# A change to a kernel

A Trainium2 kernel in Tile. Each change is traced through the code before it is run; then its result is given, and at the end why.

## The inputs

From the reference program:

~~~python
D_MODEL = 1024
BATCH = 1
SEQ = 1024
DEPTH = 2
A_HEADS = 4
A_DK = 128
A_DV = 128
A_KD = A_HEADS * A_DK
A_WIDTH = A_HEADS * A_DV
A_CHUNK = 64
B_Q_HEADS = 8
B_KV_HEADS = 2
B_HEAD_DIM = 64
B_WIDTH = B_Q_HEADS * B_HEAD_DIM
B_KV_WIDTH = B_KV_HEADS * B_HEAD_DIM
WINDOW = 128
ROPE_DIM = B_HEAD_DIM // 4
ROPE_THETA = 500000.0
AB_IN_WIDTH = 2 * A_KD + 2 * A_WIDTH + B_WIDTH + 2 * B_KV_WIDTH
AB_OUT_WIDTH = A_WIDTH + B_WIDTH
POOL_WINDOWS = (2, 4, 8, 16)
POOL_GROUPS = 4
POOL_GROUP = D_MODEL // POOL_GROUPS
D_FF = 2816
CONV_WIDTH = 3
N_EVEN = (DEPTH + 1) // 2
N_ODD = DEPTH // 2
ALPHA = (2.0 * DEPTH) ** 0.25
BETA = (8.0 * DEPTH) ** -0.25
LN_EPS = 1e-5
RMS_EPS = 1e-6
kernel_name = "hybrid_hgrn2_swa_pool_convffn_deepnorm"
F32 = jnp.float32
_drawn_inputs = setup_inputs
def setup_inputs(seed: int = 0) -> dict:
    key = jax.random.key(seed)
    ks = jax.random.split(key, 20)
    n = jax.random.normal
    D = D_MODEL
    x = n(ks[0], (BATCH, SEQ, D), F32)
    c = n(ks[1], (BATCH, D), F32)
    offs = jax.random.randint(ks[2], (BATCH, 1), 0, 4096, dtype=jnp.int32)
    positions = offs + jnp.arange(SEQ, dtype=jnp.int32)[None, :]
    ada_w = n(ks[3], (DEPTH, D, 6 * D), F32) * D ** -0.5
    ada_b = 0.02 * n(ks[4], (DEPTH, 6 * D), F32)
    ln_g = 1.0 + 0.02 * n(ks[5], (DEPTH, 2, D), F32)
    ln_b = 0.02 * n(ks[6], (DEPTH, 2, D), F32)
    ab_w_in = n(ks[7], (N_EVEN, D, AB_IN_WIDTH), F32) * D ** -0.5
    ab_w_out = n(ks[8], (N_EVEN, AB_OUT_WIDTH, D), F32) * (AB_OUT_WIDTH ** -0.5 * BETA)
    hgrn_lb_raw = 0.5 * n(ks[9], (N_EVEN, A_KD), F32)
    hgrn_norm_g = 1.0 + 0.02 * n(ks[10], (N_EVEN, A_DV), F32)
    attn_sinks = 0.5 * n(ks[11], (N_EVEN, B_Q_HEADS), F32)
    pool_w = n(ks[12], (N_ODD, POOL_GROUPS, POOL_GROUP, POOL_GROUP), F32) * (POOL_GROUP ** -0.5 * BETA)
    pool_scale = 1.0 + 0.02 * n(ks[13], (N_ODD, D), F32)
    ffn_w_up = n(ks[14], (DEPTH, D, 2 * D_FF), F32) * D ** -0.5
    ffn_conv_w = n(ks[15], (DEPTH, CONV_WIDTH, D_FF), F32) * CONV_WIDTH ** -0.5
    ffn_conv_b = 0.02 * n(ks[16], (DEPTH, D_FF), F32)
    ffn_w_down = n(ks[17], (DEPTH, D_FF, D), F32) * (D_FF ** -0.5 * BETA)
    return {"x": x, "c": c, "positions": positions, "ada_w": ada_w, "ada_b": ada_b,
            "ln_g": ln_g, "ln_b": ln_b, "ab_w_in": ab_w_in, "ab_w_out": ab_w_out,
            "hgrn_lb_raw": hgrn_lb_raw, "hgrn_norm_g": hgrn_norm_g, "attn_sinks": attn_sinks,
            "pool_w": pool_w, "pool_scale": pool_scale, "ffn_w_up": ffn_w_up,
            "ffn_conv_w": ffn_conv_w, "ffn_conv_b": ffn_conv_b, "ffn_w_down": ffn_w_down}
def setup_inputs(seed=0):
    import zlib
    import numpy as np
    out = dict(_drawn_inputs(seed))
    spreads = {}
    factors = {'ada_b': 2.831,
     'hgrn_norm_g': 25.859,
     'attn_sinks': 34.689,
     'pool_scale': 23.691,
     'ffn_conv_b': 8.0}
    for name, (base, spread) in spreads.items():
        noise = np.random.default_rng([zlib.crc32(name.encode()), seed]).standard_normal(out[name].shape)
        drawn = base * np.exp(spread * noise) if base else spread * noise
        out[name] = __import__('jax').numpy.asarray(drawn.astype(out[name].dtype))
    for name, factor in factors.items():
        out[name] = (out[name] * factor).astype(out[name].dtype)
    return out
~~~

## The kernel

This version passes the check below. Parts that the changes do not touch are left out, as marked.

~~~python
from contextlib import ExitStack
import numpy as np
import concourse.bass as bass
import concourse.tile as tile
from concourse import mybir
from concourse._compat import with_exitstack
F32 = mybir.dt.float32
F32R = mybir.dt.float32r
I32 = mybir.dt.int32
U8 = mybir.dt.uint8
AF = mybir.ActivationFunctionType
ALU = mybir.AluOpType
PSUM = bass.MemoryType.PSUM
P = 128
D = 1024
T = 1024
NH = 2
HT = T // NH
NT = HT // P
KT = D // P
FF = 2816
FT = FF // P
CHUNKS = ((0, 8), (8, 8), (16, 6))
HK = KT // 2
FP = FT // 2
DEPTH = 2
ALPHA = (2.0 * DEPTH) ** 0.25
LN_EPS = 1e-5
RMS_EPS = 1e-6
LEVELS = (1, 2, 4, 8, 16, 32, 64)
NEG = -1.0e30
TWO_PI = 2.0 * np.pi
INV_2PI = float(np.float32(1.0 / TWO_PI))
MAGIC = 12582912.0
C1 = 6.28125
C2 = float(np.float32(np.float16(TWO_PI - C1)))
C3 = float(np.float32(TWO_PI - C1 - C2))
PI_F = 3.1415925
T2_BUFS = 19
E2_BUFS = 6
B4_BUFS = 10
A4_BUFS = 16
R_SWA = 1
R_HEAD = 0.9
R_NP = 3
WS_BUFS = 4
WH_BUFS = 4
AHEAD = 2
KEEP = 5
PIN = 1
EARLY = (16, 22)
EARLY_CONV = (0, 12)
FILL = 0.65
HEADS_Q = (0, 4, 1, 5, 2, 6, 3, 7)
@with_exitstack
def trunk(ctx: ExitStack, tc: tile.TileContext, a: dict, out: bass.AP):
    nc = tc.nc
    V, S, PE = nc.vector, nc.scalar, nc.tensor
    cp = ctx.enter_context(tc.tile_pool(name="cp", bufs=1))
    wp = ctx.enter_context(tc.tile_pool(name="wp", bufs=1))
    hp = ctx.enter_context(tc.tile_pool(name="hp", bufs=A4_BUFS))
    dp = ctx.enter_context(tc.tile_pool(name="dp", bufs=1, space=bass.MemoryType.DRAM))
    tp = ctx.enter_context(tc.tile_pool(name="tp", bufs=1))
    sp = ctx.enter_context(tc.tile_pool(name="sp", bufs=1))
    pm = ctx.enter_context(tc.tile_pool(name="pm", bufs=4, space=PSUM))
    pa = ctx.enter_context(tc.tile_pool(name="pa", bufs=4, space=PSUM))
    def t2(name, w=HT):
        return tp.tile([P, HT + 16], F32, tag="t2", name=name, bufs=T2_BUFS)[:, :w]
    def e2(name):
        return tp.tile([P, HT], F32, tag="e2", name=name, bufs=E2_BUFS)
    def b4(name):
        return tp.tile([P, 1024], F32, tag="b4", name=name, bufs=B4_BUFS)
    def sm(shape, name, bufs=4, dt=F32):
        return sp.tile(shape, dt, tag=name, name=name, bufs=bufs)
    def mm(name):
        return pm.tile([P, 512], F32, tag="mm", name=name)
    def ax(name):
        return pa.tile([P, 512], F32, tag="ax", name=name)
    def col(t, i):
        return t[:, i : i + 1]
    active = []
    def start(gen, rate):
        active.append([gen, rate, 0])
        return gen
    def tick():
        for item in list(active):
            item[2] += item[1]
            while item[2] >= 1:
                item[2] -= 1
                with ExitStack() as order:
                    for i in behind:
                        order.enter_context(tc.issue_after(i.ins))
                    over = next(item[0], active) is active
                if over:
                    active.remove(item)
                    break
    def finish(gen=None, keep=0):
        if gen is not None:
            for _ in gen:
                pass
            active[:] = [x for x in active if x[0] is not gen]
        else:
            while len(active) > keep:
                for _ in active.pop(0)[0]:
                    pass
    def load(name, shape, dt=F32, src=None):
        t = cp.tile(shape, dt, tag=name, name=name)
        nc.sync.dma_start(t, a[name] if src is None else src)
        return t
    cb = load("c", [P, D], src=a["c"].broadcast_to([P, D]))
    S.activation(cb, cb, AF.Silu)
    adab = load("ada_bT", [P, 96])
    mean_f = t2("mean_f", P)
    V.memset(mean_f, 1.0 / D)
    mean_w = cp.tile([P, P], F32R, tag="mean_w", name="mean_w")
    S.copy(mean_w, mean_f)
    mean_c = mean_w[:, 0:1].bitcast(F32)
    mods = {
        (l, ch): cp.tile([P, KT], F32, tag=f"mod{l}{ch}", name=f"mod{l}{ch}")
        for l in range(DEPTH)
        for ch in range(6)
    }
    done = set()
    def ada_tile(l, ch, k):
        w = wp.tile([P, 1024], F32, tag="ws", name="adast", bufs=WS_BUFS)
        nc.sync.dma_start(w, a["ada_wT"][l, ch * KT + k])
        V.tensor_tensor_reduce(
            out=w, in0=w, in1=cb, scale=1.0, scalar=0.0, op0=ALU.mult, op1=ALU.add,
            accum_out=col(mods[l, ch], k),
        )
    def ada_bias(l, ch, k0=0, k1=KT):
        m = mods[l, ch][:, k0:k1]
        c0 = l * 48 + ch * KT
        V.tensor_tensor(m, m, adab[:, c0 + k0 : c0 + k1], ALU.add)
    def ada_iter():
        for l, ch in ((0, 2), (0, 4), (0, 3), (0, 5), (1, 1), (1, 0), (1, 2), (1, 4), (1, 3), (1, 5)):
            for k in range(KT):
                ada_tile(l, ch, k)
                if k == KT - 1:
                    ada_bias(l, ch)
                    done.add((l, ch))
                yield
    filler = ada_iter()
    pace = [FILL, 0]
    def fill():
        pace[1] += pace[0]
        while pace[1] >= 1:
            pace[1] -= 1
            next(filler, None)
    def need(*keys):
        while not all(k in done for k in keys):
            next(filler)
    def wgran(src, n=1024, hl=None):
        st = wp.tile([P, 1024], F32, tag="ws", name="wst", bufs=WS_BUFS)
        nc.sync.dma_start(st[:, :n], src)
        return parts(st, n, hl)
    def again(src, key, n, hl):
        if hl is None:
            t = wp.tile([P, 2, 1024], F32R, tag="wh", name="whl", bufs=WH_BUFS)
            hl = (t[:, 0, :], t[:, 1, :])
        nc.sync.dma_start(hl[1][:, :n].bitcast(F32), wlo[key])
        st = wp.tile([P, 1024], F32, tag="ws", name="wst", bufs=WS_BUFS)
        nc.sync.dma_start(st[:, :n], src)
        S.copy(hl[0][:, :n], st[:, :n])
        return hl
    wlo = {}
    def parts(st, n=1024, hl=None):
        if hl is None:
            t = wp.tile([P, 2, 1024], F32R, tag="wh", name="whl", bufs=WH_BUFS)
            hl = (t[:, 0, :], t[:, 1, :])
        made[:] = split(hl[0][:, :n], hl[1][:, :n], st[:, :n])
        return hl
    made = []
    behind = []
    worder = []
    for hf in range(NH):
        if hf:
            worder += [("w_tok", g, i) for i in range(2) for g in range(3)]
        for hd in range(4):
            if hf or hd:
                worder += [("w_feat", 2 * hd), ("w_feat", 2 * hd + 1)]
            worder += [("w_tok", 3 + hd, 0), ("w_tok", 3 + hd, 1)]
    for hf in range(NH):
        worder += [("w_out", j) for j in range(KT)]
    for l in range(DEPTH):
        worder += [("w_up", l, i) for i in range(EARLY[l])]
        worder += [("late", l, i) for i in range(EARLY[l])]
        worder += [("pair", l, i) for i in range(EARLY[l], FT)]
        for hf in range(NH):
            final = (l, hf) == (DEPTH - 1, NH - 1)
            for g in range(KT // 2):
                for c0, n in CHUNKS[:2] if final else CHUNKS:
                    worder += [("w_dn", l, hf, j, c0, n) for j in (2 * g, 2 * g + 1)]
            if final:
                worder += [("w_dn", l, hf, j, *CHUNKS[2]) for j in range(KT)]
    fetched = []
    splits = {}
    def stage(src):
        st = wp.tile([P, 1024], F32, tag="ws", name="wst", bufs=WS_BUFS)
        nc.sync.dma_start(st, src)
        return st
    def pair_weights(l, i, whole):
        wa, wb = stage(a["w_up"][l, i]), stage(a["w_up"][l, FT + i])
        a11, a12, a21, a22 = wa[:, :512], wa[:, 512:], wb[:, :512], wb[:, 512:]
        ga = parts(wa) if whole else None
        f = wp.tile([P, 1024], F32, tag="ws", name="wsum", bufs=WS_BUFS)
        V.tensor_tensor(f[:, :512], a21, a22, ALU.add)
        V.tensor_tensor(f[:, 512:], f[:, :512], a11, ALU.subtract)
        s4 = t2("s4")
        V.tensor_tensor(s4, a12, f[:, 512:], ALU.subtract)
        V.tensor_tensor(a21, a11, a21, ALU.subtract)
        gf = parts(f)
        gb = parts(wb)
        t = b4("gs").bitcast(F32R)
        gs = parts(s4, 512, (t[:, :512], t[:, 512:]))
        half = lambda g, i: tuple(x[:, i * 512 : (i + 1) * 512] for x in g)
        g = {"s1": half(gf, 0), "s2": half(gf, 1), "s3": half(gb, 0), "a22": half(gb, 1), "s4": gs}
        if whole:
            g |= {"a11": half(ga, 0), "a12": half(ga, 1)}
        return g
    def fetch():
        if worder:
            key = worder.pop(0)
            if key[0] == "w_dn":
                _, l, hf, j, c0, n = key
                hl = None
                if (l, hf, c0 + n) == (DEPTH - 1, NH - 1, FT) and j < KEEP:
                    hl = a4("wkeep"), a4("wkeep")
                src = a["w_dn"][l, j][:, c0 * P : (c0 + n) * P]
                if hf == 0:
                    w = wgran(src, n * P)
                    wlo[l, j, c0] = dram(f"wl{l}{j}{c0}", n * P)
                    nc.sync.dma_start(wlo[l, j, c0], w[1][:, : n * P].bitcast(F32))
                else:
                    w = again(src, (l, j, c0), n * P, hl)
                fetched.append((key, w))
            elif key[0] in ("pair", "late"):
                fetched.append((key, pair_weights(*key[1:], key[0] == "pair")))
            else:
                fetched.append((key, wgran(a[key[0]][key[1:]])))
                if key[0] == "w_up":
                    splits[key] = list(made)
    def weight(*key, ahead=AHEAD):
        while len(fetched) < ahead + 1 and worder:
            fetch()
        k, w = fetched.pop(0)
        assert k == key, (k, key)
        return w
    def split(hi, lo, src):
        return S.copy(hi, src), V.tensor_tensor(lo, src, hi.bitcast(F32), ALU.subtract)
    PASSES = ((0, 0), (0, 1), (1, 0))
    def gemm(ps, w, act, nk):
        n = nk * len(PASSES)
        i = 0
        for k in range(nk):
            for wi, hi in PASSES:
                PE.matmul(ps, w[wi][:, k * P : (k + 1) * P], act(k, hi), start=i == 0, stop=i == n - 1)
                i += 1
            if k == (nk + 2) // 3 - 1 or k == (2 * nk + 2) // 3 - 1:
                tick()
        fill()
    def rsqrt(v, n, name):
        y = sm([P, NT], name + "y")[:, :n]
        t = sm([P, NT], name + "t")[:, :n]
        V.tensor_scalar(y.bitcast(I32), v.bitcast(I32), 1, None, ALU.logical_shift_right)
        V.tensor_scalar(y.bitcast(I32), y.bitcast(I32), -1.0, float(0x5F3759DF), ALU.mult, ALU.add)
        for _ in range(3):
            V.scalar_tensor_tensor(t, y, -0.5, y, ALU.mult, ALU.mult)
            V.tensor_tensor(t, t, v, ALU.mult)
            V.scalar_tensor_tensor(y, t, 1.5, y, ALU.add, ALU.mult)
        return y
# ... lines 272 to 316 left out
    def ln_vecs(i, l, sc, sh):
        g, b = lng[:, i * KT : (i + 1) * KT], lnb[:, i * KT : (i + 1) * KT]
        q = [cp.tile([P, KT], F32, tag=f"v{i}{z}", name=f"v{i}{z}") for z in range(4)]
        o = cp.tile([P, KT], F32, tag=f"v{i}o", name=f"v{i}o")
        V.tensor_scalar(o, mods[l, sc], 1.0, None, ALU.add)
        V.tensor_tensor(q[0], g, o, ALU.mult)
        V.tensor_tensor(q[1], b, o, ALU.mult)
        V.tensor_tensor(q[1], q[1], mods[l, sh], ALU.add)
        V.tensor_scalar(q[2], g, ALPHA, None, ALU.mult)
        V.tensor_scalar(q[3], b, ALPHA, None, ALU.mult)
        return q
    def modulate(n, j, sv, tv, hl, act=False, keep=None):
        hf = t2("hf")
        S.activation(hl[j][:, 0, :], n, AF.Identity, bias=col(tv, j), scale=col(sv, j))
        if act:
            S.activation(hf, n, AF.Identity, bias=col(tv, j), scale=col(sv, j))
        else:
            V.tensor_scalar(hf, n, col(sv, j), col(tv, j), ALU.mult, ALU.add)
        V.tensor_tensor(hl[j][:, 1, :], hf, hl[j][:, 0, :].bitcast(F32), ALU.subtract)
        if keep is not None:
            (nc.scalar if act else nc.sync).dma_start(keep, hf)
    def a4(name):
        return hp.tile([P, 1024], F32R, tag="a4", name=name)
    def two(t):
        return t.rearrange("p (two t) -> p two t", two=2)
    def hl8(name):
        return [two(a4(f"{name}_{j}")) for j in range(KT)]
    s0 = cp.tile([P, KT], F32, tag="s0", name="s0")
    t0 = mods[0, 0]
    h0 = [hl8("h0_0"), None]
    def load_h0(hf):
        for k in range(KT):
            x = t2("x0")
            nc.sync.dma_start(x, a["xT"][hf, k])
            modulate(x, k, s0, t0, h0[hf])
            yield
    def first_h0():
        for k in range(KT):
            for ch in (1, 0):
                ada_tile(0, ch, k)
                ada_bias(0, ch, k, k + 1)
            V.tensor_scalar(col(s0, k), col(mods[0, 1], k), 1.0, None, ALU.add)
            x = t2("x0")
            nc.sync.dma_start(x, a["xT"][0, k])
            modulate(x, k, s0, t0, h0[0], act=k > 0)
            yield
    def tok_products(ps, w, h, k, t, first, last):
        for pi, (wi, hi) in enumerate(PASSES):
            PE.matmul(
                ps[t // 2][:, (t % 2) * 256 : (t % 2 + 1) * 256],
                h[k][:, hi, t * P : (t + 1) * P],
                w[wi][:, (k % 4) * 256 : (k % 4 + 1) * 256],
                start=first and pi == 0 and t % 2 == 0,
                stop=last and pi == 2 and t % 2 == 1,
            )
    def swa_tiles(hf):
        z = [b4(f"z{g}_{hf}").rearrange("p (t c) -> p t c", t=NT) for g in range(3)]
        ps = [[mm("zt"), mm("zt")], [mm("zt"), ax("zt")], [ax("zt"), ax("zt")]]
        return z, ps
    def swa_copy(z, ps):
        for g in (0, 2, 1):
            for t in range(0, NT, 2):
                put = V.tensor_copy if t else S.copy
                put(z[g][:, t : t + 2, :], ps[g][t // 2].rearrange("p (t c) -> p t c", t=2))
    def swa_in(hf):
        z, ps = swa_tiles(hf)
        w = None
        for k in range(KT):
            if k % 4 == 0:
                w = [weight("w_tok", g, k // 4) for g in range(3)]
            for g in range(3):
                for t in range(NT):
# ... lines 389 to 429 left out
    def head_in(hd, hf, pf=None):
        h = h0[hf]
        act = lambda k, hi: h[k][:, hi, :]
        if pf is None:
            ps = mm("af")
            gemm(ps, weight("w_feat", 2 * hd), act, KT)
        else:
            ps = pf[0]
# ... lines 438 to 443 left out
        if pf is None:
            ps = mm("aq")
            gemm(ps, weight("w_feat", 2 * hd + 1), act, KT)
        else:
            ps = pf[1]
# ... lines 449 to 451 left out
        tick()
        w = [weight("w_tok", 3 + hd, i) for i in range(2)]
        z = b4(f"zh{hd}_{hf}").rearrange("p (t c) -> p t c", t=NT)
        for t in range(0, NT, 2):
# ... lines 456 to 481 left out
    icnt = cp.tile([P, 4, 16], F32, tag="icnt", name="icnt")
    nc.sync.dma_start(icnt, a["icnt"].broadcast_to([P, 4, 16]))
    lmask = cp.tile([P, 7 * 256], U8, tag="lmask", name="lmask")
    for i in range(2):
        st = wp.tile([P, 1024], F32, tag="ws", name="lmst", bufs=WS_BUFS)
# ... lines 487 to 491 left out
    nsink = cp.tile([P, 8], F32, tag="nsink", name="nsink")
    V.tensor_scalar(nsink, sink, -1.0, None, ALU.mult)
    raw = load("lb_raw", [P, 4])
    lb = cp.tile([P, 4], F32, tag="lb", name="lb")
    omlb = cp.tile([P, 4], F32, tag="omlb", name="omlb")
    lbr = cp.tile([P, 4], F32, tag="lbr", name="lbr")
# ... lines 498 to 504 left out
    posf = cp.tile([P, 8], F32, tag="posf", name="posf")
    V.tensor_copy(posf, posi)
    freq = load("freq", [P, 8], src=a["freq"].broadcast_to([P, 8]))
    ang = cp.tile([P, 8, 8], F32, tag="ang", name="ang")
    kk = cp.tile([P, 8, 8], F32, tag="kk", name="kk")
    sin = cp.tile([P, 8, 8], F32, tag="sin", name="sin")
    cos = cp.tile([P, 8, 8], F32, tag="cos", name="cos")
# ... lines 512 to 519 left out
    for cst in (C1, C2, C3):
        V.scalar_tensor_tensor(ang, kk, -cst, ang, ALU.mult, ALU.add)
    V.tensor_scalar(ang, ang, PI_F, -PI_F, ALU.min, ALU.max)
    S.activation(sin, ang, AF.Sin)
    V.tensor_scalar(kk, ang, -1.0, None, ALU.mult)
# ... lines 525 to 546 left out
    def mixer_swa(z, hf):
# ... lines 548 to 564 left out
        def queries(t):
            qp = ax("qp")
            for j in range(4):
                PE.transpose(qp[:, j * P : (j + 1) * P], z[j // 2][:, t, (j % 2) * P : (j % 2 + 1) * P], ident)
            qT = t2("qT")
            S.copy(qT, qp)
            return qT
        def scores(t, qT):
# ... lines 573 to 582 left out
            for jj in range(0, 4, 2):
# ... lines 584 to 607 left out
                yield
            V.scalar_tensor_tensor(ngm, mxs, -1.0, nsink, ALU.mult, ALU.min)
            V.tensor_tensor(es, sink, ngm, ALU.add)
            S.activation(es, es, AF.Exp)
# ... lines 612 to 677 left out
    def mixer_head(st, hd, hf):
# ... lines 679 to 681 left out
        def level(lhs, rhs):
            ps = ax("att")
            for c in range(NT):
                s = slice(c * P, (c + 1) * P)
                PE.matmul(ps[:, s], lhs[:, s], rhs[:, s], start=True, stop=True)
            return ps
# ... lines 688 to 715 left out
        for c in range(NT):
            PE.transpose(kp[:, c * P : (c + 1) * P], K[:, c * P : (c + 1) * P], ident)
        kt = q
        S.copy(kt, kp)
        yield
        yield
        up = ax("up")
        for c in range(NT):
            if hf == NH - 1 and c == NT - 1:
                continue
            PE.matmul(up[:, c * P : (c + 1) * P], kt[:, c * P : (c + 1) * P], z[:, c, 0:P], start=True, stop=True)
        st_in = [states.get(hd)]
        for c in range(NT):
            if hf == NH - 1 and c == NT - 1:
                continue
            new = cp.tile([P, P], F32, tag="st", name="st", bufs=10)
            if st_in[c] is None:
                V.tensor_copy(new, up[:, 0:P])
            else:
                V.scalar_tensor_tensor(new, st_in[c], col(cur, c), up[:, c * P : (c + 1) * P], ALU.mult, ALU.add)
            st_in.append(new)
        states[hd] = st_in[-1]
        yield
        op = ax("ho")
        for c in range(NT):
            s = slice(c * P, (c + 1) * P)
            PE.matmul(op[:, s], att[:, s], z[:, c, 0:P], start=True, stop=st_in[c] is None)
            if st_in[c] is not None:
                PE.matmul(op[:, s], Q[:, s], st_in[c], start=False, stop=True)
            if c == 1:
                yield
        ssq = sm([P, NT], "ssq", 2)
        junk = sm([P, P], "junk", 1)
        for c in range(NT):
            S.activation(junk, op[:, c * P : (c + 1) * P], AF.Square, accum_out=col(ssq, c))
        V.tensor_scalar(ssq, ssq, 1.0 / P, RMS_EPS, ALU.mult, ALU.add)
        y = rsqrt(ssq, NT, "rms")
        sg = f
        sgv = sg.rearrange("p (c t) -> p c t", c=NT)
        S.activation(sgv, z[:, :, P:256], AF.Sigmoid)
        V.tensor_tensor(sgv, sgv, z[:, :, P:256], ALU.mult)
        V.tensor_tensor(sgv, sgv, normg.unsqueeze(1).broadcast_to([P, NT, P]), ALU.mult)
        yield
        o = t2("og")
        og[hf, hd] = o
        for c in range(NT):
            s = slice(c * P, (c + 1) * P)
            V.scalar_tensor_tensor(o[:, s], op[:, s], col(y, c), sg[:, s], ALU.mult, ALU.mult)
        yield
    def join_head(hf, hd):
        o = o_hl[hf]
        ps = ax("ogT")
        for c in range(NT):
            s = slice(c * P, (c + 1) * P)
            PE.transpose(ps[:, s], og[hf, hd][:, s], ident)
        split(o[hd][:, 0, :], o[hd][:, 1, :], ps)
    def join_swa(hf):
        o = o_hl[hf]
        for i in range(2):
            for g in range(2):
                j = 4 + 2 * i + g
                split(o[j][:, 0, :], o[j][:, 1, :], ob[hf][i][:, g, :])
    def swa_chain(z, hf):
        yield from mixer_swa(z, hf)
        while o_hl[hf] is None:
            yield
        join_swa(hf)
        yield
    def head_chain(st, hd, hf):
        yield from mixer_head(st, hd, hf)
        yield
        while o_hl[hf] is None:
            yield
        join_head(hf, hd)
        yield
    rs_ = [None, None]
    def outproj(hf):
        o = o_hl[hf]
        need((0, 2))
        rs_[hf] = r = [(t2 if hf or j >= 6 else e2)(f"r{hf}_{j}") for j in range(KT)]
        for j in range(KT):
            nc.sync.dma_start(r[j], a["xT"][hf, j])
            S.activation(r[j], r[j], AF.Copy, scale=ALPHA)
            ps = mm("op")
            gemm(ps, weight("w_out", j), lambda k, hi: o[k][:, hi, :], KT)
            V.scalar_tensor_tensor(r[j], ps, col(mods[0, 2], j), r[j], ALU.mult, ALU.add)
            tick()
    uh = cp.tile([P, FT, 2], F32, tag="uh", name="uh")
    hs = {}
    vecs = {}
    def ffn_prep(l, hf):
        n = rs_[hf]
        if (l, 4) not in vecs:
            need((l, 4), (l, 3))
            vecs[l, 4] = ln_vecs(2 * l, l, 4, 3)
        sv, tv, av, bv = vecs[l, 4]
        h = hs[hf] = [None if hf and j < HK else two(a4(f"hf{l}{hf}_{j}")) for j in range(KT)]
        for j in range(KT):
            hsp[l, hf, j] = dram(f"h{l}{hf}{j}")
            rsp[l, hf, j] = dram(f"r{l}{hf}{j}")
            if h[j] is None:
                f = t2("hf")
                V.tensor_scalar(f, n[j], col(sv, j), col(tv, j), ALU.mult, ALU.add)
                nc.sync.dma_start(hsp[l, hf, j], f)
            else:
                modulate(n[j], j, sv, tv, h, act=not hf and j % 2 == 0, keep=hsp[l, hf, j])
            S.activation(n[j], n[j], AF.Identity, bias=col(bv, j), scale=col(av, j))
            nc.sync.dma_start(rsp[l, hf, j], n[j])
            yield
            yield
            yield
    hsp, rsp, hid = {}, {}, {}
    def dram(name, w=HT):
        return dp.tile([P, w], F32, tag=name, name=name)
    def hidden(l, hf, i):
        if (l, hf, i // 2) not in hid:
            hid[l, hf, i // 2] = dram(f"g{l}{hf}{i // 2}", 2 * HT)
        return hid[l, hf, i // 2][:, (i % 2) * HT : (i % 2 + 1) * HT]
    def conv(l, i, u, first, last, uc=None):
        if uc is None:
            uc = t2("uc")
        S.activation(uc, u, AF.Identity, bias=col(cvb[l], i), scale=col(cvw[l], 2 * FT + i))
        for sh in (1, 2):
            cw = col(cvw[l], (2 - sh) * FT + i)
            V.scalar_tensor_tensor(uc[:, sh:], u[:, : HT - sh], cw, uc[:, sh:], ALU.mult, ALU.add)
            if first is not None:
                V.scalar_tensor_tensor(
                    uc[:, 0:sh], first[:, 2 - sh : 2], cw, uc[:, 0:sh], ALU.mult, ALU.add
                )
        if last is not None:
            S.copy(last, u[:, HT - 2 : HT])
        S.activation(uc, uc, AF.Silu)
        return uc
    right = {}
    def forms(l):
        for nm in ("t1", "t2", "t4", "t3"):
            right[nm] = []
        def blocks(k):
            b = [t2("hb") for _ in range(4)]
            for t, (hf, k_) in zip(b, ((0, k), (1, k), (1, HK + k), (0, HK + k))):
                nc.sync.dma_start(t, hsp[l, hf, k_])
            return b
        nxt = blocks(0)
        yield
        for k in range(HK):
            b11, b12, b22, b21 = nxt
            if k < HK - 1:
                nxt = blocks(k + 1)
            yield
            V.tensor_tensor(b11, b12, b11, ALU.subtract)
            t = two(b4("t1").bitcast(F32R))
            split(t[:, 0, :], t[:, 1, :], b11)
            right["t1"].append((t[:, 0, :], t[:, 1, :]))
            yield
            V.tensor_tensor(b11, b22, b11, ALU.subtract)
            t = two(b4("t2").bitcast(F32R))
            split(t[:, 0, :], t[:, 1, :], b11)
            right["t2"].append((t[:, 0, :], t[:, 1, :]))
            yield
            V.tensor_tensor(b21, b21, b11, ALU.subtract)
            t = [t2("t4").bitcast(F32R) for _ in range(2)]
            split(t[0], t[1], b21)
            right["t4"].append(t)
            yield
            V.tensor_tensor(b12, b22, b12, ALU.subtract)
            t = two(a4("t3"))
            split(t[:, 0, :], t[:, 1, :], b12)
            right["t3"].append((t[:, 0, :], t[:, 1, :]))
            yield
    def product(ps, w, blk, start, stop):
        for k in range(HK):
            for pi, (wi, hi) in enumerate(PASSES):
                PE.matmul(
                    ps, w[wi][:, k * P : (k + 1) * P], blk[k][hi],
                    start=start and k == pi == 0, stop=stop and k == HK - 1 and pi == 2,
                    skip_group_check=True,
                )
            if k == 1:
                tick()
        fill()
        tick()
    def half_blocks(hf):
        b = [h if h is None else (h[:, 0, :], h[:, 1, :]) for h in hs[hf]]
        return b[:HK], b[HK:]
    kept = {}
    def early(l):
        b11, b21 = half_blocks(0)
        prev = None
        def end(q):
            i, w, x = q
            product(x, w[1], b21, False, True)
            if i < EARLY_CONV[l]:
                uc = e2("u1")
                S.copy(uc, x)
                S.copy(uh[:, i, :], uc[:, HT - 2 : HT])
            else:
                uc = conv(l, i, x, None, uh[:, i, :], e2("uc"))
            kept[l, i, 1] = dram(f"e{l}{i}")
            nc.scalar.dma_start(kept[l, i, 1], uc)
        for i in range(EARLY[l]):
            g = weight("w_up", l, i, ahead=3)
            w = [tuple(z[:, q * 512 : (q + 1) * 512] for z in g) for q in range(2)]
            behind[:] = splits.get(("w_up", l, i + PIN), [])
            x, s1 = mm("px"), e2("s1")
            product(x, w[0], b11, True, True)
            S.copy(s1, x)
            kept[l, i, 0] = dram(f"s{l}{i}")
            nc.scalar.dma_start(kept[l, i, 0], s1)
            if prev is not None:
                end(prev)
            prev = i, w, x
        behind.clear()
        end(prev)
    def paired(l):
        b11, b21 = half_blocks(0)
        _, b22 = half_blocks(1)
        prev = None
        def load_kept(i):
            if i < EARLY[l]:
                t = e2("s1"), e2("u1")
                for q in range(2):
                    nc.sync.dma_start(t[q], kept[l, i, q])
                return t
        nxt = load_kept(0)
        def end1(q):
            i, w, y, z, u1, uc1, u2, v2 = q
            product(y, w["a22"], right["t4"], False, True)
            V.tensor_tensor(uc1, uc1, y, ALU.mult)
            nc.sync.dma_start(hidden(l, 0, i), uc1)
        def end2(q):
            i, w, y, z, u1, uc1, u2, v2 = q
            product(z, w["s4"], b22, False, True)
            V.tensor_tensor(u2, u2, z, ALU.add)
            uc2 = conv(l, i, u2, uh[:, i, :] if i < EARLY[l] else u1[:, HT - 2 : HT], None)
            V.tensor_tensor(uc2, uc2, v2, ALU.mult)
            nc.sync.dma_start(hidden(l, 1, i), uc2)
        for i in range(FT):
            late = i < EARLY[l]
            w = weight("late" if late else "pair", l, i, ahead=1)
            x, y, z = None if late else mm("px"), mm("py"), ax("pz")
            u2, v2 = t2("u2"), t2("v2")
            if late:
                s1, u1 = nxt
                nxt = load_kept(i + 1)
                S.copy(y, s1)
            else:
                u1 = t2("u1")
                product(x, w["a11"], b11, True, True)
                S.copy(y, x)
                if prev is not None:
                    end1(prev)
            product(y, w["s2"], right["t2"], False, True)
            S.copy(u2, y)
            if prev is not None:
                (end1 if late else end2)(prev)
            product(z, w["s1"], right["t1"], True, True)
            S.copy(v2, z)
            if late:
                if prev is not None:
                    end2(prev)
            else:
                product(x, w["a12"], b21, False, True)
                S.copy(u1, x)
            product(y, w["s3"], right["t3"], False, True)
            V.tensor_tensor(v2, v2, y, ALU.add)
            uc1 = u1 if late and i >= EARLY_CONV[l] else conv(l, i, u1, None, None)
            prev = i, w, y, z, u1, uc1, u2, v2
        end1(prev)
        end2(prev)
    gated = {}
    def down(l, hf):
        need((l, 5))
        final = (l, hf) == (DEPTH - 1, NH - 1)
        g = gated.setdefault((l, hf), [])
        nxt = gated.setdefault((l, hf + 1), [])
        def load_hidden(g=g, hf=hf):
            kp = len(g)
            st = stage(hid[l, hf, kp])
            g.append(parts(st, 1024, (a4("gh"), a4("gl")) if kp < 8 else tuple(b4("gt").bitcast(F32R) for _ in "hl")))
        def act(k, hi, q0=0, q1=HT):
            return g[k // 2][hi][:, (k % 2) * HT + q0 : (k % 2) * HT + q1]
        n = rs_[hf] = [(t2 if hf or j >= 6 else e2)(f"r{l}{hf}_{j}") for j in range(KT)]
        for j0 in range(0, KT, 2):
            ps = [mm("pd"), mm("pd")]
            for j in (j0, j0 + 1):
                nc.sync.dma_start(n[j], rsp[l, hf, j])
            last_k = CHUNKS[1 if final else 2]
            for c0, nk in CHUNKS[:2] if final else CHUNKS:
                w = [weight("w_dn", l, hf, j, c0, nk) for j in (j0, j0 + 1)]
                for k in range(c0, c0 + nk):
                    while len(g) < min(FP, k // 2 + 3):
                        load_hidden()
                    for jj in range(2):
                        for pi, (wi, hi) in enumerate(PASSES):
                            PE.matmul(
                                ps[jj], w[jj][wi][:, (k - c0) * P : (k - c0 + 1) * P], act(k, hi),
                                start=k == pi == 0, stop=k == sum(last_k) - 1 and pi == 2,
                            )
                    tick()
                    if k % 4 == 3:
                        fill()
                    if hf == 0 and j0 == KT - 2 and k % 2:
                        load_hidden(nxt, 1)
            for jj, j in enumerate((j0, j0 + 1)):
                V.scalar_tensor_tensor(n[j], ps[jj], col(mods[l, 5], j), n[j], ALU.mult, ALU.add)
        if not final:
            return
        c0, nk = CHUNKS[2]
        while len(g) < FP:
            load_hidden()
        wd = []
        for q0, q1 in ((0, HT // 2), (HT // 2, HT)):
            s = t2("lnt")[:, : q1 - q0]
            for j in range(KT):
                ps = mm("pd")
                if q0 == 0:
                    wd.append(weight("w_dn", l, hf, j, c0, nk, ahead=1))
                gemm(ps[:, : q1 - q0], wd[j], lambda k, hi: act(c0 + k, hi, q0, q1), nk)
                V.scalar_tensor_tensor(
                    n[j][:, q0:q1], ps[:, : q1 - q0], col(mods[l, 5], j), n[j][:, q0:q1], ALU.mult, ALU.add
                )
                if j == 1:
                    V.tensor_tensor(s, n[0][:, q0:q1], n[1][:, q0:q1], ALU.add)
                elif j > 1:
                    V.tensor_tensor(s, s, n[j][:, q0:q1], ALU.add)
                tick()
            start(last(hf, q0, q1, s), 100)
    hh = cp.tile([P, KT, 16], F32, tag="hh", name="hh")
    gps = cp.tile([P, KT], F32, tag="gps", name="gps")
    def pool_mix(hf):
        n = rs_[hf]
        if "pool" not in vecs:
            need((1, 1), (1, 0), (1, 2))
            vecs["pool"] = ln_vecs(1, 1, 1, 0)
            V.tensor_tensor(gps, pscale, mods[1, 2], ALU.mult)
        sv, tv, av, bv = vecs["pool"]
        W = HT + 16
        wg = None
        for gi in range(4):
            w = 2 << gi
            o = []
            for j in (2 * gi, 2 * gi + 1):
                he = t2("he", W)
                if hf == 0:
                    V.memset(he[:, 0:16], 0.0)
                else:
                    V.tensor_copy(he[:, 0:16], hh[:, j, :])
                S.activation(he[:, 16:], n[j], AF.Identity, bias=col(tv, j), scale=col(sv, j))
                if hf < NH - 1:
                    V.tensor_copy(hh[:, j, :], he[:, HT : HT + 16])
                S.activation(n[j], n[j], AF.Identity, bias=col(bv, j), scale=col(av, j))
                yield
                cur = he
                step = 1
                while step < w:
                    b = 16 - (w - 2 * step)
                    nx = t2("he2", W)
                    V.tensor_tensor(nx[:, b:], cur[:, b:], cur[:, b - step : W - step], ALU.add)
                    cur = nx
                    step *= 2
                    yield
                if hf == 0:
                    V.tensor_tensor(cur[:, 16:32], cur[:, 16:32], icnt[:, gi, :], ALU.mult)
                V.scalar_tensor_tensor(cur[:, 16:], cur[:, 16:], 1.0 / w, he[:, 16:], ALU.mult, ALU.subtract)
                t = two(b4("po").bitcast(F32R))
                split(t[:, 0, :], t[:, 1, :], cur[:, 16:])
                o.append(t)
                yield
            if gi % 2 == 0:
                wg = wgran(a["pool_w"][gi // 2])
            yield
            for u in range(2):
                ps = ax("pp")
                i = 0
                for k in range(2):
                    for wi, hi in PASSES:
                        b = (gi % 2) * 512 + k * 256 + u * P
                        PE.matmul(ps, wg[wi][:, b : b + P], o[k][:, hi, :], start=i == 0, stop=i == 5)
                        i += 1
                j = 2 * gi + u
                V.scalar_tensor_tensor(n[j], ps, col(gps, j), n[j], ALU.mult, ALU.add)
                yield
    def between(hf):
        yield from layer_norm(rs_[hf])
        yield from pool_mix(hf)
        yield from layer_norm(rs_[hf])
        yield from ffn_prep(1, hf)
    def last(hf, t0=0, t1=HT, s=None):
        r = [x[:, t0:t1] for x in rs_[hf]]
        yield from layer_norm(r, t1 - t0, s)
        for j in range(KT):
            i = 3 * KT + j
            if t1 == HT and s is not None and j % 2:
                V.tensor_scalar(r[j], r[j], col(lng, i), col(lnb, i), ALU.mult, ALU.add)
            else:
                S.activation(r[j], r[j], AF.Identity, bias=col(lnb, i), scale=col(lng, i))
            queue = nc.scalar if t1 - t0 < HT and t1 == HT and j % 2 else nc.sync
            queue.dma_start(out[j, :, hf * HT + t0 : hf * HT + t1], r[j])
            yield
    def norm_prep(hf):
        yield from layer_norm(rs_[hf])
        yield from ffn_prep(0, hf)
    def rest(gen, l):
        yield from gen
        yield from forms(l)
    h0[1] = hl8("h0_1")
    a_gens, b_gens = [], []
    for hf, gens in enumerate((a_gens, b_gens)):
        if hf:
            z_swa = swa_in(hf)
        gens.append(start(swa_chain(z_swa, hf), R_SWA))
        if hf == 0:
            start(load_h0(1), 0.5)
        for hd in range(4):
            st = head_in(hd, hf, pf if hf == hd == 0 else None)
            gens.append(start(head_chain(st, hd, hf), R_HEAD))
        o_hl[hf] = hl8(f"o_{hf}")
    for g in a_gens:
        finish(g)
    outproj(0)
    for g in b_gens:
        finish(g)
    pa_ = start(norm_prep(0), R_NP)
    outproj(1)
    finish(pa_)
    pace[0] = 0
    pb_ = start(rest(norm_prep(1), 0), 1.5)
    for l in range(DEPTH):
        early(l)
        finish(pb_)
        pace[0] = 0.4
        paired(l)
        pace[0] = 1
        down(l, 0)
        pa_ = start(last(0) if l == DEPTH - 1 else between(0), 2)
        down(l, 1)
        finish(pa_)
        if l < DEPTH - 1:
            pb_ = start(rest(between(1), 1), 2.5)
    finish()
def _layout(i):
    c = np.ascontiguousarray
    f = {}
    x = i["x"][0]
    f["xT"] = c(x.T.reshape(KT, P, NH, HT).transpose(2, 0, 1, 3))
    f["c"] = c(i["c"].reshape(1, D))
    f["ada_wT"] = c(i["ada_w"].transpose(0, 2, 1).reshape(DEPTH, 48, P, D))
    f["ada_bT"] = c(i["ada_b"].reshape(DEPTH * 48, P).T)
    f["ln_gT"] = c(i["ln_g"].reshape(4 * KT, P).T)
    f["ln_bT"] = c(i["ln_b"].reshape(4 * KT, P).T)
    w = i["ab_w_in"][0]
    aq, af, ai, ag = (w[:, n * 512 : (n + 1) * 512] for n in range(4))
    bq, bk, bv = w[:, 2048:2560], w[:, 2560:2688], w[:, 2688:2816]
    feat = [m[:, h * P : (h + 1) * P] for h in range(4) for m in (af, aq)]
    f["w_feat"] = c(np.stack([m.reshape(KT, P, P).transpose(1, 0, 2).reshape(P, 1024) for m in feat]))
    bqp = np.concatenate([bq[:, h * 64 : (h + 1) * 64] for h in HEADS_Q], axis=1)
    tok = [bqp[:, :256], bqp[:, 256:], np.concatenate([bk, bv], axis=1)]
    tok += [np.concatenate([ai[:, h * P : (h + 1) * P], ag[:, h * P : (h + 1) * P]], axis=1) for h in range(4)]
    f["w_tok"] = c(np.stack([m.reshape(2, 4, P, 256).transpose(0, 2, 1, 3).reshape(2, P, 1024) for m in tok]))
    wo = i["ab_w_out"][0]
    rows = [wo[:512]]
    for g in range(4):
        rows += [wo[512 + g * 64 : 512 + (g + 1) * 64], wo[512 + (4 + g) * 64 : 512 + (5 + g) * 64]]
    wo = np.concatenate(rows, axis=0)
    f["w_out"] = c(wo.reshape(KT, P, KT, P).transpose(2, 1, 0, 3).reshape(KT, P, 1024))
    f["lb_raw"] = c(i["hgrn_lb_raw"][0].reshape(4, P).T)
    f["norm_g"] = c(i["hgrn_norm_g"].reshape(1, P))
    f["sinks"] = c(i["attn_sinks"].reshape(1, 8))
    f["pos"] = c(i["positions"][0].reshape(8, P).T)
    f["pool_w"] = c(i["pool_w"][0].reshape(2, 2, 2, P, 256).transpose(0, 3, 1, 2, 4).reshape(2, P, 1024))
    f["pscaleT"] = c(i["pool_scale"][0].reshape(KT, P).T)
    f["w_up"] = c(i["ffn_w_up"].reshape(DEPTH, KT, P, 2 * FT, P).transpose(0, 3, 2, 1, 4).reshape(DEPTH, 2 * FT, P, 1024))
    f["conv_w"] = c(i["ffn_conv_w"].reshape(DEPTH, 3 * FT, P).transpose(0, 2, 1))
    f["conv_b"] = c(i["ffn_conv_b"].reshape(DEPTH, FT, P).transpose(0, 2, 1))
    f["w_dn"] = c(i["ffn_w_down"].reshape(DEPTH, FT, P, KT, P).transpose(0, 3, 2, 1, 4).reshape(DEPTH, KT, P, FF))
    f["ident"] = np.eye(P, dtype=np.float32)
    s = np.arange(P)
    masks = []
    for m in LEVELS:
        b = np.arange(P // (2 * m))
        on = (s[:, None] // (2 * m) == b[None, :]) & (s[:, None] % (2 * m) < m)
        masks.append(np.tile(np.repeat(on[:, :, None], m, axis=2).reshape(P, 64), (1, NT)))
    f["lmask"] = np.concatenate(masks, axis=1).astype(np.float32)
    q, k = np.arange(P)[:, None] + P, np.arange(2 * P)[None, :]
    rel = q - k
    f["smask"] = np.where((rel >= 0) & (rel < P), 0.0, NEG).astype(np.float32)
    f["freq"] = (np.float32(500000.0) ** (-np.arange(0, 16, 2, dtype=np.float32) / np.float32(16))).astype(np.float32).reshape(1, 8)
    t = np.arange(16)
    f["icnt"] = np.stack([w / np.minimum(t + 1, w) for w in (2, 4, 8, 16)]).astype(np.float32).reshape(1, 4, 16)
    return f
def kernel(**inputs):
    import concourse.bacc as bacc
    from concourse.bass_utils import run_bass_kernel_spmd
    arrays = _layout({k: np.asarray(v) for k, v in inputs.items()})
    nc = bacc.Bacc("TRN2", target_bir_lowering=False, num_devices=1, dynamic_dma_scratch_size=1024)
    aps = {
        k: nc.dram_tensor(f"in_{k}", v.shape, mybir.dt.from_np(v.dtype), kind="ExternalInput").ap()
        for k, v in arrays.items()
    }
    out = nc.dram_tensor("out_x", (KT, P, T), F32, kind="ExternalOutput").ap()
    with tile.TileContext(nc) as tc:
        trunk(tc, aps, out)
    r = run_bass_kernel_spmd(nc, [{f"in_{k}": v for k, v in arrays.items()}], core_ids=[0])
    y = r.results[0]["out_x"]
    return np.ascontiguousarray(y.reshape(D, T).T).reshape(1, T, D)
~~~

## The check

Each version is built for the chip and then run in the instruction-level simulator with its race detector on. The run must end, and the outputs must be finite and agree with the reference within bounds. A version can fail by a data race, a semaphore race, a deadlock, NaN or inf, wrong values, a read of memory that it has not written, or a refusal by the build. The simulator fills memory that was never written with NaN and refuses most reads of bytes that still belong to an earlier tile. Tile gives a tile its slot at its first write; tiles of one tag take their slots in the order in which the code first writes them, while other ready work may be reordered; a deadlock over slots is found when the kernel is built.

## Change 1, to the kernel above

~~~diff
--- before.py
+++ after.py
@@ -913,7 +913,7 @@
             kept[l, i, 1] = dram(f"e{l}{i}")
             nc.scalar.dma_start(kept[l, i, 1], uc)
         for i in range(EARLY[l]):
-            g = weight("w_up", l, i, ahead=3)
+            g = weight("w_up", l, i, ahead=min(3, EARLY[l] - i))
             w = [tuple(z[:, q * 512 : (q + 1) * 512] for z in g) for q in range(2)]
             behind[:] = splits.get(("w_up", l, i + PIN), [])
             x, s1 = mm("px"), e2("s1")
~~~

### Trace

1. One hunk, in `early(l)`. The argument of `weight("w_up", l, i, ...)` changes from `ahead=3` to `ahead=min(3, EARLY[l] - i)`. It moves the place in the code where some `fetch()` calls are issued. The touched rings are `ws` (4), `wh` (4), `t2` through `s4` (19) and `b4` through `gs` (10). No shape, pool or operand changes.

2. Value by trip, l=0, `EARLY[0]`=16. For i=0..13, `16 - i` is at least 3, so ahead is 3 as before. At i=14 it is 2; at i=15 it is 1. For l=1 with 22, trips 0..19 keep 3, trip 20 gets 2, trip 21 gets 1. The value never reaches 0.

3. Contents of `fetched`. At i=13, `while len(fetched) < ahead + 1` fills to four: w_up 13, 14, 15, late 0. At i=14 three are wanted and 14, 15, late 0 are there, so nothing is fetched. At i=15 two are wanted: 15, late 0. Formerly late 1 and late 2 were fetched in these trips. Now early ends with [late 0].

4. Does the pop order still match? `worder` is consumed from its front and `fetched` is a FIFO. After early(0), `paired` asks for ("late", 0, 0), which is the head, so `assert k == key` holds. Entering early, the earlier default `AHEAD`=2 leaves two w_up keys, fewer than four. Closed.

5. Does `behind[:] = splits.get(("w_up", l, i + PIN), [])` still find its entry? It needs key i+1 fetched by the time `weight` returns. At i=14 key 15 has been fetched since i=12. At i=15 there is no w_up 16, so the list is empty, as the default gives. Each `splits[key]` is a copy of `made`, taken at its own fetch. No instruction is pinned behind a later one.

6. First trips of `paired(0)`. At i=0, ahead=1 wants two, so late 1 is fetched after `finish(pb_)`. At i=1 late 2 is fetched; at i=2 late 3. The old code also fetched late 3 at i=2, so from there on the fetch schedule is the same.

7. Can `wh` block? Four slots in order: w12, w13, w14, w15, then late 0's gf and gb, late 1's gf and gb. Late 0's pair follows w12 and w13. Its gf waits for `end` of w12, whose `product(x, w[1], b21, False, True)` comes in trip 13 and needs no late weight; gb likewise needs the end of w13. Late 1's pair follows w14 and w15, whose last reads are in the final trip and in the closing `end(prev)`, all emitted before the fetch. At i=1, late 2's gf follows gf0, whose s2 and s1 were read in trip 0. Its gb follows gb0, whose last read is a22 in `end1(prev)` of trip 1; that comes after late 1's s2 product in the code, already loaded, and needs `right["t4"]`. No read in that chain needs late 2. Closed.

8. Can `b4` block? At full build, `forms` holds four t1 and four t2, eight of ten. Late 0's gs makes nine and late 1's ten. Late 2's gs is the eleventh and waits for late 0's gs, read by `product(z, w["s4"], b22, False, True)` in `end2(prev)` of trip 1. That product uses late 0's s4 and `hs[1]`, not late 2. Moving late 1 and late 2 past `finish(pb_)` lets every remaining `forms` tile take its slot before them, so a t1 or t2 tile is less exposed to a gs held until `paired`.

9. `t2` and `ws`. The s4 of a late weight frees when its split into gs is done; late 2's s4 waits on late 0's `end2` in trip 1, as a later late weight waits on that of the one two before it. `wb` waits on gb only, settled in step 7. In l=1 the `pool_w` granule takes a `wh` slot in a generator driven by `tick`; ticks are called from `product`, which the hunk leaves alone. Bodies of `layer_norm` are left out, but their order against early's products does not change; the late fetches only move later.

10. Data. `pair_weights` reads only `a["w_up"]`, an input, so delay cannot expose unwritten bytes. `kept` writes and `load_kept(0)` stand in the same order, and Tile derives the dependence through each DRAM tile. PSUM tiles `px`, `py` and `pz` and their start flags are unaltered, so for `px` and `pz` the accumulation rule of the Trainium skill's PSUM page, that a group's first matmul clears the written bits, is met as before. The arithmetic is identical.

11. Weighing. No fault was found. The riskiest place is late 2's gb and gs, requested at `paired` trip 1 while late 0 still holds them. It is closed by `(end1 if late else end2)(prev)` and the following `end2(prev)`, which free both without needing late 2. The forecast is a pass, with less prefetch at the end of early and perhaps a short stall there.

Verdict before the run: it passes the check (chance of passing: 96 in 100).

### Result

The version passed the check. It also gave the right result on a Trainium2 chip.

## Why change 1 passed

A near version deadlocked:

~~~text
DeadlockException: Deadlock detected!
Tile whl_5989 (needed by I-5990, InstTensorCopy from kernel.py::250) is waiting for a slot of tag 'wh' of pool 'wp' (bufs=4); all of that tag's slots are held by whl_5839, whl_5842, whl_5912, whl_5915.
Tile t2_6114 (needed by I-6115, InstTensorCopy from kernel.py::250) is waiting for a slot of tag 'b4' of pool 'tp' (bufs=10); all of that tag's slots are held by gs_5845, gs_5918, gs_5995, t1_5944, t1_6034, t1_6093, t1_6110, t2_5957, t2_6044, t2_6097.
Tile py_6513 (needed by I-6521, InstTensorCopy from kernel.py::960) is waiting for a slot of tag 'mm' of pool 'pm' (bufs=4); all of that tag's slots are held by py_6130, py_6181, py_6292, py_6402.
[cut]
~~~

From that version to this one:

~~~diff
--- before.py
+++ after.py
@@ -48,5 +48,5 @@
 AHEAD = 2
 KEEP = 5
-PIN = 2
+PIN = 1
 EARLY = (16, 22)
 EARLY_CONV = (0, 12)
@@ -914,5 +914,5 @@
             nc.scalar.dma_start(kept[l, i, 1], uc)
         for i in range(EARLY[l]):
-            g = weight("w_up", l, i, ahead=3)
+            g = weight("w_up", l, i, ahead=min(3, EARLY[l] - i))
             w = [tuple(z[:, q * 512 : (q + 1) * 512] for z in g) for q in range(2)]
             behind[:] = splits.get(("w_up", l, i + PIN), [])
@@ -1140,5 +1140,5 @@
     finish(pa_)
     pace[0] = 0
-    pb_ = start(rest(norm_prep(1), 0), 1.0)
+    pb_ = start(rest(norm_prep(1), 0), 1.5)
     for l in range(DEPTH):
         early(l)
~~~

The tight tag is `b4`, with ten slots. `forms` keeps four `t1` and four `t2` tiles that `paired` reads, and each late weight adds one `gs`. A `gs` is freed only by `product(z, w["s4"], b22, False, True)` in `paired`, which comes after `product(y, w["s2"], right["t2"], False, True)` over all four `t2` blocks.

With `ahead=min(3, EARLY[l] - i)`, `early` fetches only late 0. One `gs` plus eight makes nine, and late 1 and late 2 come after `finish(pb_)`.

In the near version `ahead=3` fetched late 0, 1 and 2 in trips 13, 14 and 15. The message shows it: gs_5845, gs_5918 and gs_5995, four `t1` and three `t2` fill ten slots, and t2_6114, the fourth `t2`, waits. whl_5989 (likely late 2's `gf`) waits behind late 0 and 1.

The rate helped the earlier passing kernel, likely in layer 0: 29 products, 58 ticks, precede trip 15's fetch, giving 58 steps at 1.0 and 87 at 1.5, so `forms` was ahead of gs_5995's counterpart. The cap with rate 1.0 is not run; by the slot count the cap suffices. The rule comes from the code and the message.

The trace in hindsight. The forecast was right. Step 8 decided it: eight form tiles, late 0's `gs` nine, late 1's ten, and the form tiles ahead of late 1 and 2. Its "less exposed" is mild, since one `gs` plus eight is nine of ten. Step 11 ranked late 2's wait in `paired` as riskiest; the near run points to the fourth `t2`, which at rate 1.0 is written in `finish(pb_)`, before `paired`; step 8 covers it.

Step 9 leaned on the left-out `layer_norm`, and its doubt about `wh` and `pool_w` is settled by the pass.

To carry over. When a prefetch depth changes, count the slots of every tag that fetched-ahead tiles share with tiles a generator has still to write, and check whether the held ones are freed only by work that needs those later tiles.
